# A change to a kernel

A Trainium2 kernel in raw Bass. Each change is traced through the code before it is run; then its result is given, and at the end why.

## The inputs

From the reference program:

~~~python
D_MODEL = 1024
BATCH = 1
SEQ = 256
DEPTH = 1
DEC_BATCH = 8
DEC_SEQ = 4
PAST_LEN = 2048
PAGE_SIZE = 128
D_MIX = D_MODEL
W_RWKV = D_MIX // 2
N_R = 64
H_R = W_RWKV // N_R
LORA_W = D_MODEL // 16
LORA_A = D_MODEL // 16
LORA_G = D_MODEL // 8
R_PROJ = 3 * W_RWKV + LORA_W + LORA_A + LORA_G
GN_EPS = 64e-5
W_GDN = D_MIX - W_RWKV
D_G = 128
H_G = W_GDN // D_G
GDN_CONV_DIM = 3 * W_GDN
CONV_W = 4
G_PROJ = GDN_CONV_DIM + W_GDN + 2 * H_G
P_TOT = R_PROJ + G_PROJ
GDN_CHUNK = 64
N_MEM = 256
H_X = 4
D_X = D_MODEL // H_X
N_EXPERTS = 32
TOP_K = 4
D_FF = D_MODEL
SWIGLU_LIMIT = 7.0
SWIGLU_ALPHA = 1.702
MOE_BLOCK = 128
RMS_EPS = 1e-6
kernel_name = 'hymba_rwkv7_gdn_memx_moe_step'
F32 = jnp.float32
~~~

The reference program's inputs, by name, type and shape:

~~~text
x_prompt: float32 [1, 256, 1024]
x_sample: float32 [8, 4, 1024]
mem_prompt: float32 [1, 256, 1024]
state_rwkv: float32 [1, 8, 8, 64, 64]
state_rwkv_shift: float32 [1, 8, 1792]
state_gdn: float32 [1, 8, 4, 128, 128]
state_gdn_conv: float32 [1, 8, 3, 1536]
cache_mem_k: float32 [1, 8, 256, 4, 256]
cache_mem_v: float32 [1, 8, 256, 4, 256]
norm_mix: float32 [1, 1024]
w_in: float32 [1, 1024, 3848]
mu_shift: float32 [1, 1792]
w0: float32 [1, 512]
w2_decay: float32 [1, 64, 512]
a0: float32 [1, 512]
a2_iclr: float32 [1, 64, 512]
g2_gate: float32 [1, 128, 512]
k_k: float32 [1, 512]
k_a: float32 [1, 512]
r_k: float32 [1, 8, 64]
lnx_w: float32 [1, 512]
lnx_b: float32 [1, 512]
conv_w: float32 [1, 4, 1536]
a_log: float32 [1, 4]
dt_bias: float32 [1, 4]
gdn_norm_w: float32 [1, 128]
w_out: float32 [1, 1024, 1024]
norm_cross: float32 [1, 1024]
norm_mem: float32 [1, 1024]
wq_x: float32 [1, 1024, 1024]
wk_x: float32 [1, 1024, 1024]
wv_x: float32 [1, 1024, 1024]
wo_x: float32 [1, 1024, 1024]
norm_ffn: float32 [1, 1024]
router_w: float32 [1, 1024, 32]
router_b: float32 [1, 32]
w1_e: float32 [1, 32, 1024, 2048]
b1_e: float32 [1, 32, 2048]
w2_e: float32 [1, 32, 1024, 1024]
b2_e: float32 [1, 32, 1024]
final_norm: float32 [1024]
~~~

## The kernel

This version passes the check below. Parts that the changes do not touch are left out, as marked.

~~~python
from contextlib import ExitStack
import concourse.bass as bass
from concourse import mybir
F32 = mybir.dt.float32
I32 = mybir.dt.int32
ALU = mybir.AluOpType
ACT = mybir.ActivationFunctionType
AXX = mybir.AxisListType.X
P = 128
D = 1024
KC = D // P
TP, NB, TS = 256, 8, 4
# ... lines 13 to 18 left out
R_PROJ = 3 * HR * NR + 256
# ... lines 20 to 30 left out
HX, DX = 4, 256
NE, TOPK = 32, 4
# ... lines 33 to 40 left out
        self.sem, self.n = sem, 0
# ... lines 42 to 61 left out
def build(nc, a, out):
    DEAD.clear()
    outer = ExitStack()
    with outer:
        def sb(st, name, shape, dt=F32, side="left"):
            return st.enter_context(nc.sbuf_tensor(name, shape, dt, side=side))
        ps = outer.enter_context(nc.psum_tensor("ps", [P, 8, 512], F32))
        ident = sb(outer, "ident", [P, P])
        ones = sb(outer, "ones", [P, P])
        x = sb(outer, "x", [P, 3, D])
# ... lines 72 to 81 left out
class Ahead:
    def __init__(self, nc, a, outer, sb):
        self.nc, self.a, self.outer, self.sb = nc, a, outer, sb
    def start(self):
        sem = semaphores(self.nc, self.outer, "ah")
# ... lines 87 to 89 left out
        self.wa = self.sb(self.outer, "wa", [P, KC, D], side="right")
# ... lines 91 to 99 left out
    def more(self):
        self.wb = self.sb(self.outer, "wb", [P, KC, D], side="right")
    def experts(self):
        self.wc, self.wd = (self.sb(self.outer, n, [P, HK, 2 * D], side="right") for n in ("wc1", "wd1"))
        self.w2 = self.sb(self.outer, "w2", [P, 2, HK, D], side="right")
        self.rw = self.big[:, 2304:2304 + KC * NE].rearrange("p (c e) -> p c e", c=KC)
        self.rb = self.big[:, 3542:3542 + NE]
# ... lines 107 to 109 left out
    def first_experts(self, sp):
# ... lines 111 to 115 left out
        for h in range(2):
            sp.dma_start(self.w2[:, h].unsqueeze(1), self.w2_d[h][:, 0:1]).then_inc(self.w2_in[h], 16)
        for h, w in enumerate((self.wc, self.wd)):
            sp.dma_start(w[:, :, :].unsqueeze(1), self.w1_d[h][:, 1:2]).then_inc(self.w1_in1[h], 16)
# ... lines 120 to 183 left out
def kv_views(kvb):
    return (kvb[:, 0:KC * NM].rearrange("p (n m) -> p n m", n=KC),
            kvb[:, KC * NM:KC * NM + 2 * D].rearrange("p (i n) -> p i n", i=2))
# ... lines 187 to 191 left out
        self.kind, self.i, self.group, self.at, self.n = kind, i, group, at, n
def pieces():
    cols, seq = [], []
    def group(c0, tiles):
        n = sum(min(P, w) for _, _, w in tiles)
        at = 0
# ... lines 198 to 200 left out
        cols.append((c0, n))
# ... lines 202 to 209 left out
def front(nc, a, out, sb, ps, ident, ones, x, g8, eps, m):
    with ExitStack() as st:
        sem = semaphores(nc, st, "in")
# ... lines 213 to 220 left out
        row = rc[0:1 + NB, 0:R_PROJ]
        prev, cvr, shr = rc[0:NS, 0:R_PROJ], rc[0:NB * NJ, 0:CONV], rc[NB * NJ:NS, 0:R_PROJ]
        h_tm = m.kvb[:, 0:3 * D].rearrange("p (i d) -> p i d", i=3)
        memx = rc[:, 0:2 * D].rearrange("p (i d) -> p i d", i=2)
# ... lines 225 to 244 left out
        def load_w(eng, g):
            c0, n = cols[g]
            eng.dma_start(wst[g % NG][:, :, 0:n], w_view[:, :, c0:c0 + n]).then_inc(w_in[g % NG], 16)
# ... lines 248 to 259 left out
        first = sb(st, "first", [P, 2, P])
# ... lines 261 to 285 left out
        with nc.Block() as block:
            @block.sync
            def _(sp):
# ... lines 289 to 321 left out
                sp.dma_start(out[3][0], row[0:1, :]).then_inc(stored, 16)
                sp.dma_start(out[9][0], row[1:1 + NB, :]).then_inc(stored, 16)
# ... lines 324 to 386 left out
            def _(pe):
# ... lines 388 to 528 left out
                def spread_norms(g):
# ... lines 530 to 532 left out
                    for i in range(HG):
                        r = slice(NS * i, NS * i + NS)
                        ins = nc.tensor.matmul(ps[:, 1 + i, 0:WV], first[r, g, :], nrm[r, g, 0:WV], start=True, stop=True,
# ... lines 536 to 586 left out
            def _(act):
# ... lines 588 to 622 left out
                for i, (_, n) in enumerate(TILES):
# ... lines 624 to 627 left out
                    nc.scalar.activation(stat[:n, i, 1:2], stat[:n, i, 0:1], ACT.Sqrt, bias=eps[:n, 0:1],
                                         scale=1.0 / D).then_inc(x_root, 1)
# ... lines 630 to 635 left out
                for t in range(len(seq)):
# ... lines 637 to 656 left out
                    elif t == 8:
# ... lines 658 to 661 left out
                        for i in range(2):
                            nc.scalar.activation(stat[:, i, 1:2], stat[:, i, 0:1], ACT.Sqrt, bias=eps[:, 0:1],
                                                 scale=1.0 / D).then_inc(mem_root, 1)
# ... lines 665 to 708 left out
                    elif t == 22:
# ... lines 710 to 712 left out
                        for i, b in enumerate((1, 2, 4, 5)):
                            n = min(512, R_PROJ - 512 * i)
                            ins = nc.scalar.copy(row[:, 512 * i:512 * i + n], ps[:1 + NB, b, 0:n])
# ... lines 716 to 741 left out
            def _(dve):
# ... lines 743 to 807 left out
                nc.vector.tensor_reduce(once[:, :], ident[:].rearrange("p (j t) -> p t j", j=4), AXX, ALU.add)
                d.step(dve, nc.vector.memset(sc[:, :, :], 0.0))
                nc.vector.tensor_copy(first[:, 0, :], over(once[:, 0], P))
                nc.vector.tensor_scalar(first[:, 1, :], over(once[:, 0], P), DG ** -0.5, None, ALU.mult)
# ... lines 812 to 863 left out
                nc.vector.tensor_reduce(m.bmask[:], bm4[:, :, :].rearrange("p m b -> p b m"), AXX, ALU.add)
# ... lines 865 to 940 left out
def over(ap, n, at=1):
    v = ap.unsqueeze(at)
    shape = list(v.shape)
    shape[at] = n
    return v.broadcast_to(shape)
class Inversion:
    def __init__(self, nc, ps, ident, m, sem, flats, own, mb, gmx, tinv, tinvg):
# ... lines 948 to 951 left out
        at = [mb[:, 0:U, 0, :], mb[:, U:2 * U, 0, :], gd]
        tr = [tinv[:, 0:U, :], tinv[:, U:2 * U, :], tg]
        gd_ok, cut, init, c_ok, tg_ok = sem("gd"), sem("cut"), sem("init"), sem("c_ok"), sem("tg_ok")
# ... lines 955 to 958 left out
        row = (2, 0, 1)
        steps = [(lv, g) for lv in range(1, LV) for g in row]
        order = [(kind, lv, g) for lv in range(1, LV) for kind in "XZ" for g in row]
# ... lines 962 to 968 left out
        def begin_cuts(pool, mb_ok, rows_done):
            for k, (lv, g) in enumerate(steps):
# ... lines 971 to 979 left out
                nc.gpsimd.tensor_tensor(ct[g], at[g], over(m.lv64[:, lv, :], U), ALU.mult).then_inc(c_ok, 1)
        def turn(g):
            nc.vector.transpose(tt[g], tr[g]).then_inc(t_ok[g], 1)
        def starts(dve):
            for g in range(NGR + 2):
                if g < NGR:
                    if g == 2:
                        dve.wait_ge(gd_ok, 2)
                    nc.vector.tensor_tensor(tr[g], at[g], over(m.lv64[:, 0, :], U), ALU.mult).then_inc(cut, 1)
                if 1 <= g <= NGR:
                    dve.wait_ge(cut, g)
                    nc.vector.tensor_tensor(tr[g - 1], over(m.id64[:, :], U), tr[g - 1], ALU.subtract).then_inc(init, 1)
# ... lines 992 to 1062 left out
        self.nc, self.ident, self.ps, self.hTm, self.kT, self.vtm = nc, ident, ps, hTm, kT, vtm
# ... lines 1064 to 1112 left out
def sample_step(nc, a, out, sb, ps, ident, ones, m):
    with ExitStack() as st:
        sem = semaphores(nc, st, "sa")
# ... lines 1116 to 1152 left out
        with nc.Block() as block:
# ... lines 1154 to 1172 left out
            def _(pool):
# ... lines 1174 to 1179 left out
                nc.gpsimd.tensor_tensor(sct[:, :, :], ati[:, :, :], over(m.lvl[:, 1, :], 3), ALU.mult).then_inc(ct_ok, 1)
# ... lines 1181 to 1303 left out
            def _(dve):
# ... lines 1305 to 1307 left out
                for q, dst in enumerate((mb, mk)):
                    dve.wait_ge(mm, q + 1)
                    nc.vector.tensor_tensor(dst[:, :, :, :].rearrange("p q j t -> p q (j t)"),
                                            ps[:, q, :].rearrange("p (q n) -> p q n", q=2),
                                            over(m.tr4[:, :, :].rearrange("p j t -> p (j t)"), 2), ALU.mult).then_inc(tm_ok, 1)
# ... lines 1313 to 1326 left out
                dch.step(dve, nc.vector.tensor_tensor(tinv[:, :, :], ati[:, :, :], over(m.lvl[:, 0, :], 3), ALU.mult))
                nc.vector.tensor_tensor(tinv[:, :, :], over(ident[:], 3), tinv[:, :, :], ALU.subtract).then_inc(in_ok, 1)
# ... lines 1329 to 1342 left out
                nc.vector.tensor_tensor(vm[:, :, :, :], over(vc, NB, 2), over(over(m.bmask[:, :], NR, 2), 2),
# ... lines 1344 to 1359 left out
                nc.vector.tensor_tensor(um[:, :, :, :], over(un[:, :, :], NB, 2), over(over(m.bmask[:, :], NR, 2), 2),
                                        ALU.mult).then_inc(um_ok, 1)
                dve.wait_ge(ug_ok, 1)
                nc.vector.tensor_tensor(ugm[:, :, :], over(ug[:, :], NB), over(m.bmask[:, :], DG, 2),
                                        ALU.mult).then_inc(ugm_ok, 1)
                for h in range(2):
                    nc.vector.tensor_tensor(sst[:, h], sst[:, h], over(m.glb[:, NB * h:NB * h + NB], DG, 2), ALU.mult)
# ... lines 1367 to 1377 left out
                nc.vector.tensor_tensor(mst[:, :, :, :], mst[:, :, :, :], over(m.plast[:, :, NCR:], NR, 3),
# ... lines 1379 to 1416 left out
def prompt_chunks(nc, out, sb, ps, ident, ones, m):
    with ExitStack() as st:
        sem = semaphores(nc, st, "pc")
# ... lines 1420 to 1439 left out
        order = ([("kt", 0), ("kt", 1), ("vt", 0), ("vt", 1)] + [("mb", c) for c in range(2)]
                 + [("row", 0), ("row", 1)] + [("gm", i, h) for i in range(2) for h in range(2)]
# ... lines 1442 to 1456 left out
        def products(pe):
            for i, q in enumerate(order):
# ... lines 1459 to 1465 left out
                if q[0] == "row":
# ... lines 1467 to 1500 left out
        def mask_products(dve):
            for q in by_dve:
                dve.wait_ge(pe_done, order.index(q) + 1)
                b = ps[:, bank[q], :]
                if q[0] == "row":
# ... lines 1506 to 1510 left out
                elif q[0] == "gm":
                    if q[1:] == (0, 0):
# ... lines 1513 to 1516 left out
                        dch.step(dve, nc.vector.tensor_tensor(dtm[:, :, 1, :], dt[:, :, :],
                                                              over(m.tri[:], NG), ALU.mult))
# ... lines 1519 to 1522 left out
                else:
                    u = PAIRS * q[1]
                    dst = mb if q[0] == "mb" else mk
                    nc.vector.tensor_tensor(dst[:, u:u + PAIRS], b.rearrange("p (u j t) -> p u j t", u=PAIRS, j=2),
                                            over(m.tr64h[:, :, :], PAIRS), ALU.mult).then_inc(v_done, 1)
# ... lines 1528 to 1622 left out
        with nc.Block() as block:
# ... lines 1624 to 1630 left out
            def _(pool):
                spread_rows(pool)
                inv.begin_cuts(pool, [(v_done, 1 + by_dve.index(("mb", 2 * g + 1))) for g in range(2)],
                               (pe_done, 1 + order.index(("row", 1))))
# ... lines 1635 to 1700 left out
            def _(dve):
# ... lines 1702 to 1705 left out
                for c in range(NCR):
# ... lines 1707 to 1724 left out
                    nc.vector.tensor_tensor(new, new, over(m.plast[:, :, c], NR, 2),
# ... lines 1726 to 1742 left out
def read_out(nc, out, sb, ps, ident, eps, m, ahead):
    with ExitStack() as st:
        sem = semaphores(nc, st, "ro")
# ... lines 1746 to 1754 left out
        with nc.Block() as block:
# ... lines 1756 to 1781 left out
            def _(dve):
                d.step(dve, nc.vector.tensor_reduce(mom[:, 0, :], y[:, :, :], AXX, ALU.add))
                d.step(dve, nc.vector.tensor_scalar(mom[:, 0, :], mom[:, 0, :], 1.0 / NR, None, ALU.mult))
                d.step(dve, nc.vector.tensor_tensor(y[:, :, :], y[:, :, :], over(mom[:, 0, :], NR, 2), ALU.subtract))
                d.step(dve, nc.vector.tensor_tensor(sqr, y[:, :, :], y[:, :, :], ALU.mult))
                nc.vector.tensor_reduce(mom[:, 1, :], sqr, AXX, ALU.add).then_inc(v_ok, 1)
                dve.wait_ge(v_ok, 1)
                d.step(dve, nc.vector.tensor_tensor(sqg, g[:, :, :], g[:, :, :], ALU.mult))
                nc.vector.tensor_reduce(mom[:, 3, 0:9], sqg, AXX, ALU.add).then_inc(v_ok, 1)
# ... lines 1791 to 1793 left out
                nc.vector.tensor_tensor(y[:, 0:16, :], y[:, 0:16, :], over(mom[:, 2, 0:16], NR, 2), ALU.mult).then_inc(
                    spread, 1)
                for q in range(4):
                    r, h = slice(NS * q, NS * q + NS), q % 2
                    ins = nc.vector.tensor_tensor(ye[r, :, 64 * h:64 * h + 64], y[r, 16:18, :],
                                                  over(mom[r, 2, 16:18], NR, 2), ALU.mult)
# ... lines 1800 to 1802 left out
                nc.vector.tensor_tensor(g[:, :, :], g[:, :, :], over(mom[:, 3, 0:9], DG, 2), ALU.mult).then_inc(gok, 1)
# ... lines 1804 to 1811 left out
                for p in range(PAIRS):
                    for h in range(2):
                        r = slice(64 * h, 64 * h + 64)
                        c0 = P * (p // 2) + 64 * (p % 2) + NS * h
                        ins = scaled(r, p, slice(TP, T), ps[r, 4, c0:c0 + NS])
# ... lines 1817 to 1849 left out
def attention(nc, a, out, ahead, sb, ps, ident, ones, x, g8, stat, eps, m):
    with ExitStack() as st:
        sem = semaphores(nc, st, "at")
        oT = ahead.oT = sb(ahead.outer, "oT", [P, KC, T])
        with ExitStack() as s0:
# ... lines 1855 to 1864 left out
            with ExitStack() as s1:
# ... lines 1866 to 1877 left out
                with nc.Block() as block:
# ... lines 1879 to 1948 left out
                    def _(act):
                        def square(k, i):
                            n = TILES[i][1]
                            nc.scalar.activation(junk[:n, D * (k % 2):D * (k % 2) + D], x[:n, i, :], ACT.Square,
# ... lines 1953 to 1971 left out
                        nc.scalar.activation(rstd[:, 2:3], ps[:, 7, 0:1], ACT.Sqrt, bias=eps[:, 0:1],
                                             scale=1.0 / D).then_inc(root_ok, 1)
                        act.wait_ge(sq_ok, 3)
                        nc.scalar.activation(rstd[:, 0:2], stat[:, 0:2, 0], ACT.Sqrt, bias=eps[:, 0:1],
                                             scale=1.0 / D).then_inc(root_ok, 1)
# ... lines 1977 to 1980 left out
                    def _(dve):
                        nc.vector.tensor_copy(rep4[:, :, :], over(ident[:NS, :NS], 4)).then_inc(rep_ok, 1)
# ... lines 1983 to 1986 left out
                        def keep(i, cs, done):
# ... lines 1988 to 1990 left out
                            nc.vector.tensor_tensor(hT[:, 0:cs, t0:t0 + n], src.rearrange("p (c t) -> p c t", c=cs),
                                                    over(g8[:, 1, 0:cs], n, 2), ALU.mult).then_inc(done, 1)
# ... lines 1993 to 2009 left out
def attend(nc, sb, ps, ident, qT, kT, v, oT, rstd, hT, qm, cache):
    with ExitStack() as st:
        sem = semaphores(nc, st, "ax")
# ... lines 2013 to 2027 left out
        with nc.Block() as block:
# ... lines 2029 to 2040 left out
            def _(pe):
# ... lines 2042 to 2091 left out
                for h in range(HX):
                    pe.wait_ge(t_ok, h + 1)
                    for dc in range(2):
                        for mt in range(2):
                            c0 = DX * h + P * dc
                            ins = nc.tensor.matmul(ps[:, out_bank[h], TP * dc:TP * dc + TP], v[:, mt, c0:c0 + P],
# ... lines 2098 to 2126 left out
            def _(dve):
                def largest(h):
                    dve.wait_ge(s_done, h + 1)
                    ch.step(dve, nc.vector.tensor_reduce(mx[:, 0, 2 * h:2 * h + 2],
                                                         ps[:, h, :].rearrange("p (i m) -> p i m", i=2), AXX, ALU.max,
# ... lines 2132 to 2134 left out
                def divide(h):
                    dve.wait_ge(e_ok, 2 * h + 2)
                    ch.step(dve, nc.vector.reciprocal(mx[:, 2, 2 * h:2 * h + 2], mx[:, 1, 2 * h:2 * h + 2]))
                    nc.vector.tensor_tensor(pr[:, 2 * h:2 * h + 2, :], pr[:, 2 * h:2 * h + 2, :],
                                            over(mx[:, 2, 2 * h:2 * h + 2], NM, 2), ALU.mult).then_inc(n_ok, 1)
# ... lines 2140 to 2161 left out
                ch.step(dve, nc.vector.tensor_reduce(smx[:, 0:1], ps[:, 7, 0:NM], AXX, ALU.max, negate=True))
# ... lines 2163 to 2202 left out
class Cache:
    def __init__(self, nc, a, sb, st, wb):
        sem = semaphores(nc, st, "ca")
        own = sb(st, "kvc", [P, 5, 2, D])
# ... lines 2207 to 2220 left out
CAP = 64
HK = 4
NQ = P
LIST = 2 * NE
def w1_view(a):
    return a["w1_e"][0].rearrange("e (h p c) n -> h p e c n", h=2, c=HK)
def load_w1(sp, a, ahead, h):
    w = (ahead.wa, ahead.wb)[h]
    sp.dma_start(w[:, :, :].rearrange("p (c g) n -> p c (g n)", g=2).unsqueeze(1),
                 w1_view(a)[h][:, 0:1]).then_inc(ahead.w1_in[h], 16)
def experts(nc, a, out, ahead, sb, ps, ident, ones, x, g8, stat, eps):
    with ExitStack() as st:
        sem = semaphores(nc, st, "mo")
        w2, w1_d, w2_d = ahead.w2, ahead.w1_d, ahead.w2_d
        w1 = [[w[:, :, :].rearrange("p (c g) n -> p c (g n)", g=2) for w in (ahead.wa, ahead.wb)],
              [w[:, :, :] for w in (ahead.wc, ahead.wd)]]
        w1_in, w2_in = [ahead.w1_in, ahead.w1_in1], ahead.w2_in
        gfx, big = ahead.gfx, ahead.big
        oT = ahead.oT
        early, later = (t[:, :, :].rearrange("p c t -> p (c t)") for t in (ahead.yT, oT))
        h_tm = early[:, 0:2 * D].rearrange("p (i d) -> p i d", i=2)
        part = early[:, 2 * D:2 * D + DX]
        code = big[:, 3976:3976 + 3 * NE].rearrange("p (i e) -> p i e", i=3)
# ... lines 2244 to 2256 stand in the diff
        offs = early[:, 2 * D + 96:2 * D + 108].rearrange("p (i e) -> p i e", i=3)
        y = later[:, 1024:1536]
# ... lines 2259 to 2265 stand in the diff
        th_ok, at_ok, y_ok = (sem(n) for n in ("th_ok", "at_ok", "y_ok"))
# ... lines 2267 to 2276 stand in the diff
        inverted, ended, grouped, last_in = (sem(n) for n in ("inverted", "ended", "grouped", "last_in"))
        whole = {0: x[:, 0, :], 1: x[:, 1, :], 2: xs}
        once4, group4 = x[:, 2, 0:NS], x[:, 2, P:2 * P].rearrange("p (j t) -> p j t", j=4)
        group_ok = sem("group_ok")
        ends = (0, 2, 1)
        last_bank = (6, 3, 0)
        UNITS = 48
        def as_w1(u):
            return slots[u % 5].rearrange("p (c n) -> p c n", c=HK)
        def as_w2(u):
            return slots[u % 5].rearrange("p (h c n) -> p h c n", h=2, c=HK)
# ... lines 2288 to 2292 left out
        def landed(more, u):
            first = sum(1 for v in range(5, u + 1) if v % 5 == u % 5)
            second = sum(1 for v in range(5, u + 1) if v % 5 == u % 5 and v in second_units)
            if u % 5 == 2:
                return 128 * more + 144 + 16 * first, 128 * more + 144 + 16 * second
            return 64 * more + 80 + 16 * first, 16 * second
# ... lines 2299 to 2308 left out
        def gather_tile(c, b, i, hs=range(2)):
            for h in hs:
                nc.tensor.matmul(ps[:, b + h, 0:4 * CAP], h_tm[:, i, P * (HK * h + c):P * (HK * h + c) + P],
                                 sel[:, i].rearrange("p e t -> p (e t)"), start=(i == 0), stop=False)
        def gather_samples(c, b):
            for j in range(4):
                r, m = slice(NS * j, NS * j + NS), CAP * (j % 2)
                ins = nc.tensor.matmul(ps[m:m + CAP, b + j // 2, 0:4 * CAP], hs[r, c, :],
# ... lines 2317 to 2323 left out
        def take_x(dst, c, b):
            nc.vector.tensor_tensor(dst, ps[:, b:b + 2, 0:4 * CAP].rearrange("p h (e t) -> p h e t", e=4),
                                    over(over(gfx[:, :, c], 4, 2), CAP, 3), ALU.mult).then_inc(xT_ok, 1)
        def select(tiles=range(3), done=None):
            for i in tiles:
                ins = nc.vector.tensor_tensor(sel[:, i], over(iota[:, :], 4), over(offs[:, i, :], CAP, 2),
                                              ALU.is_equal)
            ins.then_inc(sel_ok if done is None else done, 1)
        def weigh(e):
            for i in range(3):
                ins = nc.vector.tensor_scalar(gsel[:, i], over(iota[:, :], 2), off[:, i:i + 1],
                                              gate[:, i, e], ALU.is_equal, ALU.mult)
            ins.then_inc(g_ok, 1)
        def extra_rounds(eng):
            return eng.value_load(tab[0:1, LIST:LIST + 1], min_val=NE // 8 - 3, max_val=LIST // 8 - 4)
        with ExitStack() as rt:
# ... lines 2340 to 2344 left out
            sides = [slice(CAP * half, CAP * half + NE) for half in range(2)]
# ... lines 2346 to 2352 left out
            lg, mask = (room(2592 + 96 * j, 3, NE) for j in range(2))
            one, two = room(2784, 3, 4, NE), room(3168, 3, 2, NE)
            top, idf, sm = room(3360, 3, 8), room(3384, 3, 8), room(3408, 3, 2)
            mrep, hit = room(2048, 3, 4, NE), room(2432, 3, NE)
            lgT = big[:NE, 2560:2560 + NS]
# ... lines 2358 to 2368 left out
            shifted, ex, masked, counted, over_ok, ranked, hit_ok, listed = (
                sem(n) for n in ("shift", "exp", "mask", "count", "over", "rank", "hit", "list"))
            m_ok, gated, g_turned, spread, b2_in, tab_ok, bias_ok, xs_in = (
                sem(n) for n in ("m_ok", "gated", "g_turned", "spread", "b2_in", "tab_ok", "bias_ok", "xs_in"))
            pool_c, d = Count(sem("pool")), Count(sem("dve"))
            quarter = [slice(NS * j, NS * j + NS) for j in range(4)]
            first_bank = (6, 3, 6, 3)
            wo = ahead.wa
            halves = [(i, half) for i in range(2) for half in range(2)]
            def turned_at(i, c):
                t0, n = TILES[i]
                b, at = (7, NS * c) if i == 2 else (2 * i + c // 4, P * (c % 4))
                return ps[:, b, at:at + n]
            with nc.Block() as block:
                @block.sync
                def _(sp):
# ... lines 2385 to 2392 stand in the diff
                    def expert(k):
                        if isinstance(k, int):
                            return slice(k, k + 1)
                        return bass.ds(sp.value_load(tab[0:1, bass.ds(k, 1)], min_val=0, max_val=NE - 1), 1)
                    def next_w1(k, s):
                        e = expert(k + 2)
# ... lines 2399 to 2406 stand in the diff
                            sp.wait_ge((w2_half, w2_done)[h], k + 1)
                            sp.dma_start(w2[:, h].unsqueeze(1), w2_d[h][:, e]).then_inc(w2_in[h], 16)
                    for s in range(8):
                        next_w1(s, s)
                        next_w2(s)
                    sp.wait_ge(tab_ok, 1)
                    more = extra_rounds(sp)
                    with sp.Fori(0, more) as j:
                        for s in range(8):
                            next_w1(8 * j + 8 + s, s)
                            next_w2(8 * j + 8 + s)
                    def second_half(e, u, h):
                        sp.dma_start(as_w2(u)[:, h].unsqueeze(1), w2_d[h][:, e]).then_inc((slot_in, half_in)[h][u % 5], 16)
                    def first_half(e, u, h):
                        sp.dma_start(as_w1(u).unsqueeze(1), w1_d[h][:, e]).then_inc(slot_in[u % 5], 16)
                    for t in range(13):
                        k = 8 * more + 8 + t
                        e = expert(k + 1)
                        sp.wait_ge(w1_half, k + 1)
# ... lines 2426 to 2432 stand in the diff
                    k = 8 * more + 8 + 13
# ... lines 2434 to 2440 stand in the diff
                    sp.wait_ge(w2_done, k + 1)
                    for h in range(2):
                        second_half(e, unit(14, 2), h)
                    e = expert(k + 2)
                    sp.wait_ge(w1_half, k + 2)
                    u = unit(15, 2)
                    second_half(e, u, 0)
                    for j, done in enumerate((half_in[u % 5], last_in)):
                        cs = slice(2 * j, 2 * j + 2)
                        sp.dma_start(as_w2(u)[:, 1, cs].unsqueeze(1), w2_d[1][:, e, cs]).then_inc(done, 16)
                    sp.wait_ge(w1_done, k + 2)
# ... lines 2452 to 2466 left out
                def _(pool):
# ... lines 2468 to 2473 left out
                    step(nc.gpsimd.iota(iota[:, :], [[1, CAP]], 0, 0, allow_small_or_imprecise_dtypes=True))
                    step(nc.gpsimd.iota(lists[:, 0, :], [[-NE, 4]], 0, 1, allow_small_or_imprecise_dtypes=True))
                    nc.gpsimd.memset(base[:, 0:NE], 1.0).then_inc(placed, 1)
# ... lines 2477 to 2481 left out
                def _(pe):
# ... lines 2483 to 2494 left out
                    def logits(i):
                        for c in range(KC):
# ... lines 2497 to 2502 left out
                            ins = nc.tensor.matmul(ps[:, 4, NE * i:NE * i + NE], hT[:, c, P * i:P * i + P], rw[:, c, :],
                                                   start=(c == 0), stop=(c == KC - 1))
                        ins.then_inc(logits_done, 1)
                    def sample_logits():
                        pe.wait_ge(kept_s, 1)
                        for c in range(KC):
                            ins = nc.tensor.matmul(ps[:NE, 6, 0:NS], rw[:, c, :], hT[:, c, TP:T], start=(c == 0),
                                                   stop=(c == KC - 1))
                        ins.then_inc(logits_done, 1)
                    def turn_logits():
                        pe.wait_ge(lgT_ok, 1)
                        for j, r in enumerate(quarter):
                            ins = nc.tensor.matmul(ps[r, 6, 2 * NE:3 * NE], lgT, ident[:NE, :NE], start=True, stop=True,
# ... lines 2516 to 2520 left out
                    def rank(i, j, first, last):
                        lhs = ones[:, :] if j < i else stri4.rearrange("p j t -> p (j t)") if i == 2 else stri
                        n = NS if i == j == 2 else P
                        return nc.tensor.matmul(ps[:, i, 0:NE], lhs, mask[:n, j, :], start=first, stop=last)
                    def route():
# ... lines 2526 to 2591 left out
                        for j in range(3):
                            for half in range(2):
                                ins = nc.tensor.matmul(ps[sides[half], 2, P * j:P * j + P], gate[:, j, :], ident[:], start=True,
                                                       stop=True, tile_position=(0, CAP * half))
# ... lines 2596 to 2603 left out
                    def combine(i, b):
                        if i == 2:
                            for j in (0, 2, 1, 3):
                                r = slice(CAP * (j // 2), CAP * (j // 2) + CAP)
                                ins = nc.tensor.matmul(ps[NS * j:NS * j + NS, b, 0:DX], gT[r, 2, NS * j:NS * j + NS],
                                                       y[r, DX * (j % 2):DX * (j % 2) + DX], start=True, stop=True,
                                                       tile_position=(CAP * (j // 2), NS * j))
                        else:
                            for half in range(2):
                                r = slice(CAP * half, CAP * half + CAP)
# ... lines 2614 to 2617 left out
                        if t is None:
                            return (w1[s % 2], [(sem, 64 * j + 16 * p + 16) for sem in w1_in[s % 2]],
                                    w2, [(sem, 16 * k + 16) for sem in w2_in])
                        u = [unit(t, part) for part in range(3)]
                        return ([as_w1(u[0]), as_w1(u[1])], [(slot_in[v % 5], landed(j, v)[0]) for v in u[:2]],
                                as_w2(u[2]), [((slot_in, half_in)[h][u[2] % 5], landed(j, u[2])[h]) for h in range(2)])
                    def first_product(j, o, s, t):
                        k, first = 8 * j + 8 * o + s, o == 0 and s == 0
                        xe, p = expert_x(s), 4 * o + s // 2
                        wu, w1_ok, _, _ = weights(j, o, s, t)
                        if s % 4 == 0:
                            pe.wait_ge(xT_ok, k + 4)
# ... lines 2630 to 2641 stand in the diff
                                for g in range(2):
                                    for half in range(2):
                                        c0 = D * g + 512 * half
                                        ins = nc.tensor.matmul(ps[CAP * half:CAP * half + CAP, g, :], xe[:, h, c, :],
                                                               wu[h][:, c, c0:c0 + 512], start=False,
                                                               stop=(h == 1 and c == HK - 1))
                            if h == 0:
                                ins.then_inc(w1_half, 1)
                            if h == 0 and first:
                                pe.wait_ge(hit_ok, 1)
                                nc.tensor.matmul(ps[:, 6, 0:2 * NE], ones[:], hit[:, 1:3, :].rearrange("p j m -> p (j m)"),
                                                 start=True, stop=True).then_inc(listed, 1)
                        ins.then_inc(w1_done, 1)
                    def additions(j, o, s, more_x):
                        k, first = 8 * j + 8 * o + s, o == 0 and s == 0
                        pe.wait_ge(y_ok, k + 1)
                        if first:
                            pe.wait_ge(b2_in, 32)
                            pe.wait_ge(tab_ok, 1)
                        combine(0, 6)
                        if more_x:
                            pe.wait_ge(sel_ok, 2 * j + 2 * o + s // 4 + 2)
                            pe.wait_ge(xT_ok, k + 4)
# ... lines 2665 to 2678 left out
                    def second_part(wd, actT, b, h, cs):
                        for c in cs:
                            for half in range(2):
                                ins = nc.tensor.matmul(ps[CAP * half:CAP * half + CAP, b, :], actT[:, c, h, :],
# ... lines 2683 to 2743 left out
                def _(act):
                    def root(i, src, bias):
                        nc.scalar.activation(rstd[:, i:i + 1], src, ACT.Sqrt, bias=bias, scale=1.0 / D).then_inc(root_ok, 1)
# ... lines 2747 to 2784 left out
                    nc.scalar.copy(mrep, over(mask, 4, 2)).then_inc(m_ok, 1)
# ... lines 2786 to 2828 left out
                    def root(at):
# ... lines 2830 to 2833 left out
                        nc.scalar.activation(stat[:, i, 1:2], ps[:, 2, 0:1] if i == 2 else stat[:, i, 0:1], ACT.Sqrt,
                                             bias=eps[:, 0:1], scale=1.0 / D).then_inc(rooted, 1)
# ... lines 2836 to 2840 left out
                    root(2)
                @block.vector
                def _(dve):
                    def add(i, b, done=None):
                        v, w = ((xs, ps[:, b, 0:DX]) if i == 2 else
                                (x[:, i, :].rearrange("p (h d) -> p h d", h=2), ps[:, b:b + 2, :]))
                        nc.vector.tensor_tensor(v, v, w, ALU.add).then_inc(add_ok if done is None else done, 1)
                    def listed_at(k):
                        if isinstance(k, int):
                            return slice(k, k + 1)
                        return bass.ds(dve.value_load(tab[0:1, bass.ds(k, 1)], min_val=0, max_val=NE - 1), 1)
                    def codes(e):
# ... lines 2853 to 2858 stand in the diff
                        nc.vector.tensor_scalar(hg[:, :], ps[:, 0, :], LIMIT, None, ALU.min).then_inc(hg_ok, 1)
                        nc.vector.tensor_scalar(hl[:, :], ps[:, 1, :], LIMIT, -LIMIT, ALU.min, ALU.max)
                        if more_x:
                            dve.wait_ge(cmb_done, 3 * k + 1)
                            add(0, 6)
                        dve.wait_ge(th_ok, k + 1)
                        nc.vector.scalar_tensor_tensor(hg[:, :], th[:, :], 1.0, hg[:, :], ALU.add, ALU.mult).then_inc(
                            glu_ok, 1)
                        dve.wait_ge(glu_ok, k + 1)
                        nc.vector.scalar_tensor_tensor(hl[:, :], hl[:, :], 1.0, hg[:, :], ALU.add, ALU.mult).then_inc(
                            act_ok, 1)
                        if not more_x:
                            dve.wait_ge(cmb_done, 3 * k + 1)
                            add(0, 6)
                        dve.wait_ge(cmb_done, 3 * k + 2)
                        add(1, 6 if more_x else 3)
                        dve.wait_ge(cmb_done, 3 * k + 3)
                        add(2, 0)
                        dve.wait_ge(gt_done, k + 1)
                        nc.vector.tensor_copy(gT[:, :, :].rearrange("p i t -> p (i t)"), ps[:, 1, 0:3 * P]).then_inc(
                            gt_ok, 1)
                        if more_x:
                            dve.wait_ge(gath_done, k + 5)
# ... lines 2882 to 2887 stand in the diff
                            weigh(e)
                        if more_x:
                            nc.vector.tensor_scalar(offs[:, :, s % 4], codes(listed_at(k + 8)), base_of(k + 8), None,
                                                    ALU.subtract).then_inc(offs_ok, 1)
                        if more_x and s % 4 == 3:
                            dve.wait_ge(offs_ok, k + 1)
                            select()
                    def add_half(k):
                        i, half = halves[k]
                        v = x[:, i, 512 * half:512 * half + 512]
                        nc.vector.tensor_tensor(v, v, ps[:, k, :], ALU.add).then_inc(added, 1)
                    def keep(i, b, cs, done):
# ... lines 2900 to 2902 left out
                        nc.vector.tensor_tensor(hT[:, cs, t0:t0 + n], ps[:, b, 0:n * k].rearrange("p (c t) -> p c t", c=k),
                                                over(g8[:, 3, cs], n, 2), ALU.mult).then_inc(done, 1)
                    def logit(i, src):
                        return nc.vector.scalar_tensor_tensor(lg[:, i, :], src, rstd[:, i:i + 1], rb, ALU.mult, ALU.add)
                    def choose(of, tiles):
# ... lines 2908 to 2914 left out
                        d.step(dve, nc.vector.tensor_tensor(one[:, of], over(over(iota[:, 0:NE], TOPK), len(tiles)),
                                                            over(idf[:, of, 0:TOPK], NE, 3), ALU.is_equal))
                        nc.vector.tensor_tensor(top[:, of, 4:8], top[:, of, 0:4], over(top[:, of, 0], 4, 2),
# ... lines 2918 to 2920 left out
                    def coded(of):
                        dve.wait_ge(masked, 1)
                        d.step(dve, nc.vector.scalar_tensor_tensor(code[:, of, :], ps[:, of, 0:NE], 1.0, mask[:, of], ALU.add,
                                                                   ALU.mult))
                        d.step(dve, nc.vector.tensor_scalar(offs[:, of, :], code[:, of, 0:4], 1.0, None, ALU.subtract))
                    nc.vector.tensor_copy(rep4, over(ident[:NS, :NS], 4)).then_inc(rep_ok, 1)
                    dve.wait_ge(summed, 1)
                    add_half(0)
                    dve.wait_ge(summed, 2)
                    add_half(1)
                    dve.wait_ge(summed, 4)
                    add_half(2)
                    dve.wait_ge(summed, 5)
                    v = x[:NS, 2, :].rearrange("p (h d) -> p h d", h=2)
                    nc.vector.tensor_tensor(v, v, ps[:NS, 5:7, :], ALU.add).then_inc(added, 1)
# ... lines 2936 to 2944 stand in the diff
                    dve.wait_ge(root_ok, 2)
                    nc.vector.reciprocal(rstd[:, 0::2], rstd[:, 0::2]).then_inc(inv_ok, 1)
                    dve.wait_ge(inv_ok, 1)
                    dve.wait_ge(ahead.rt_in, 48)
                    dve.wait_ge(logits_done, 1)
                    nc.vector.tensor_copy(lgT, ps[:NE, 6, 0:NS]).then_inc(lgT_ok, 1)
                    dve.wait_ge(placed, 1)
                    d.step(dve, nc.vector.tensor_scalar(lists[:, 1, :], lists[:, 0, :], 0.0, None, ALU.is_ge))
                    d.step(dve, nc.vector.tensor_reduce(q[:, Q_OFF:Q_OFF + 1], lists[:, 1, :], AXX, ALU.add))
                    d.step(dve, nc.vector.scalar_tensor_tensor(q[:, Q_E:Q_E + 1], q[:, Q_OFF:Q_OFF + 1], -float(NE),
                                                               lists[:, 0, 0:1], ALU.mult, ALU.add))
                    nc.vector.tensor_scalar(q[:, Q_OFF:Q_OFF + 1], q[:, Q_OFF:Q_OFF + 1], float(CAP), None, ALU.mult)
                    d.step(dve, nc.vector.tensor_scalar(q[:, Q_E:Q_E + 1], q[:, Q_E:Q_E + 1], float(NE), None, ALU.add))
                    dve.wait_ge(logits_done, 2)
                    logit(0, ps[:, 4, 0:NE])
                    dve.wait_ge(lg_turned, 1)
                    d.step(dve, logit(2, ps[:, 6, 2 * NE:3 * NE]))
# ... lines 2962 to 2974 left out
                    d.step(dve, logit(1, ps[:, 4, NE:2 * NE]))
                    choose(slice(1, 2), (1,))
                    dve.wait_ge(masked, 2)
                    dve.wait_ge(ranked, 2)
                    coded(slice(1, 3))
                    select((1, 2))
                    nc.vector.tensor_scalar(off[:, :], code[:, :, 0], 1.0, None, ALU.subtract).then_inc(off_ok, 1)
                    dve.wait_ge(ex, 1)
                    d.step(dve, nc.vector.tensor_reduce(sm[:, :, 0], top[:, :, 4:8], AXX, ALU.add))
                    d.step(dve, nc.vector.reciprocal(sm[:, :, 1], sm[:, :, 0]))
                    d.step(dve, nc.vector.tensor_tensor(top[:, :, 4:8], top[:, :, 4:8], over(sm[:, :, 1], 4, 2), ALU.mult))
                    d.step(dve, nc.vector.tensor_tensor(one, one, over(top[:, :, 4:8], NE, 3), ALU.mult))
                    d.step(dve, nc.vector.tensor_tensor(two, one[:, :, 0:2, :], one[:, :, 2:4, :], ALU.add))
                    nc.vector.tensor_tensor(gate[:, :, :], two[:, :, 0, :], two[:, :, 1, :], ALU.add).then_inc(gated, 1)
                    for c in range(2):
                        dve.wait_ge(gath_done, c + 1)
                        take_x(new_x(4 + c), c, first_bank[c])
                    dve.wait_ge(counted, 1)
                    nc.vector.tensor_tensor(q[:, Q_OVER:Q_OVER + 1], ps[:, 5, 0:1], q[:, Q_OFF:Q_OFF + 1],
                                            ALU.is_gt).then_inc(over_ok, 1)
                    d.step(dve, nc.vector.tensor_scalar(offs[:, :, :], code[:, :, 4:8], 1.0, None, ALU.subtract))
                    for c in range(2, 4):
                        dve.wait_ge(gath_done, c + 1)
                        take_x(new_x(4 + c), c, first_bank[c])
                    select()
                    dve.wait_ge(counted, 2)
                    d.step(dve, nc.vector.tensor_copy(q[:, Q_POS:Q_POS + 2], ps[:, 5, 0:2]))
                    d.step(dve, nc.vector.tensor_scalar(q[:, 6:7], q[:, Q_OVER:Q_OVER + 1], -1.0, -1000.0, ALU.add,
                                                        ALU.mult))
                    nc.vector.tensor_scalar(q[:, 7:8], q[:, Q_POS + 1:Q_POS + 2], 1.0 / 8, NE / 8 - 1 + 7.0 / 16,
                                            ALU.mult, ALU.add)
                    d.step(dve, nc.vector.tensor_tensor(q[:, Q_POS:Q_POS + 1], q[:, Q_POS:Q_POS + 1], q[:, 6:7], ALU.add))
                    nc.vector.tensor_scalar(q[:, 5:6], q[:, Q_OFF:Q_OFF + 1], 5.0 * CAP, None, ALU.subtract)
                    d.step(dve, nc.vector.tensor_scalar(hit[:, 0, :], iota[:, 0:NE], q[:, Q_POS:Q_POS + 1], None,
                                                        ALU.is_equal))
                    nc.vector.tensor_scalar(hit[:, 1, :], hit[:, 0, :], q[:, Q_E:Q_E + 1], None, ALU.mult)
                    nc.vector.tensor_scalar(hit[:, 2, :], hit[:, 0, :], q[:, 5:6], None, ALU.mult).then_inc(hit_ok, 1)
                    nc.vector.tensor_copy(tab[0:1, LIST + 1:LIST + 2], q[0:1, 7:8])
                    nc.vector.tensor_scalar(tab[0:1, LIST:LIST + 1], q[0:1, 7:8], 2.0, None, ALU.subtract)
                    nc.vector.tensor_copy(tab[0:1, 0:NE], iota[0:1, 0:NE])
                    dve.wait_ge(listed, 1)
# ... lines 3016 to 3021 stand in the diff
                        item(0, 0, s, True)
                    dve.wait_ge(tab_ok, 1)
                    more = extra_rounds(dve)
                    with dve.Fori(0, more) as j:
                        for s in range(8):
                            item(j, 1, s, True)
                    for s in range(8):
                        item(more, 1, s, True)
                    for s in range(8):
                        item(more, 2, s, s < 4)
                    nc.vector.tensor_reduce(once4, ident[:].rearrange("p (j t) -> p t j", j=4), AXX, ALU.add).then_inc(
                        group_ok, 1)
                    dve.wait_ge(group_ok, 1)
                    nc.vector.tensor_copy(group4, over(once4, 4)).then_inc(group_ok, 1)
# ... lines 3036 to 3045 left out
_INS = ['x_prompt', 'x_sample', 'mem_prompt', 'state_rwkv', 'state_rwkv_shift', 'state_gdn', 'state_gdn_conv',
# ... lines 3047 to 3049 left out
        'norm_ffn', 'router_w', 'router_b', 'w1_e', 'b1_e', 'w2_e', 'b2_e', 'final_norm']
_OUTS = [(1, TP, D), (NB, TS, D),
# ... lines 3052 to 3060 left out
    arrays, ins, outs = {}, {}, []
# ... lines 3062 to 3064 left out
        ins[name] = nc.dram_tensor(f"in_{name}_dram", arr.shape, _mybir.dt.from_np(arr.dtype),
                                   kind="ExternalInput").ap()
# ... lines 3067 to 3071 left out
~~~

## The check

Each version is built for the chip and then run in the instruction-level simulator with its race detector on. The run must end, and the outputs must be finite and agree with the reference within bounds. A version can fail by a data race, a semaphore race, a deadlock, NaN or inf, wrong values, a read of memory that it has not written, or a refusal by the build. The simulator fills memory that was never written with NaN and refuses most reads of bytes that still belong to an earlier tile.

## Change 1, to the kernel above

~~~diff
--- before.py
+++ after.py
@@ -2244,13 +2244,14 @@
         gate = early[:, 2 * D:2 * D + 3 * NE].rearrange("p (i e) -> p i e", i=3)
         tab = sb(st, "tab", [1, LIST + 2], I32)
         base, iota = big[:, 3848:3912], big[:, 3912:3976]
-        pick = early[:, 2 * D + P:2 * D + 2 * P].rearrange("p (r t) -> p r t", r=2)
         xeT = big[:, 0:2048].rearrange("p (a b h t) -> p a b h t", a=4, b=4, h=2)
         hg, hl, th = (big[:, 2048 + 512 * j:2560 + 512 * j] for j in range(3))
         xs = big[:, 3584:3840]
         sel = x[:, 2, 0:768].rearrange("p (i e t) -> p i e t", i=3, e=4)
         hs = x[:, 2, 768:1024].rearrange("p (c m) -> p c m", c=HK)
-        b1 = later[0:CAP + 2, 0:1024].rearrange("p (s n) -> p s n", s=2)
+        b1 = later[:, 0:512]
+        fold = later[:, 512:576]
+        bias_pick = later[:, 576:832].rearrange("p (s r t) -> p s r t", s=2, r=2)
         gsel = later[:, 1536:1920].rearrange("p (i r t) -> p i r t", i=3, r=2)
         gT = later[:, 1920:2304].rearrange("p (i t) -> p i t", i=3)
         off = early[:, 2 * D + 112:2 * D + 115]
@@ -2259,7 +2260,7 @@
         slots = [w.rearrange("p c n -> p (c n)") for w in (w1[0] + [w2[:, :, :, :].rearrange("p h c n -> p (h c) n")] + w1[1])]
         slot_in = [*ahead.w1_in, w2_in[0], *ahead.w1_in1]
         half_in = [sem(f"half_in{u}") for u in range(2)] + [w2_in[1]] + [sem(f"half_in{u}") for u in range(3, 5)]
-        b1_in = [sem(f"b1_in{s}") for s in range(2)]
+        b1_in, pick_ok, fold_ok = sem("b1_in"), sem("pick_ok"), sem("fold_ok")
         w1_half, w2_half = sem("w1_half"), sem("w2_half")
         w1_done, cmb_done, gath_done, gt_done, at_done, w2_done = (
             sem(n) for n in ("w1_done", "cmb_done", "gath_done", "gt_done", "at_done", "w2_done"))
@@ -2267,10 +2268,7 @@
         hg_ok, act_ok, add_ok, sel_ok, xT_ok, g_ok, gt_ok, glu_ok, off_ok, offs_ok = (
             sem(n) for n in ("hg_ok", "act_ok", "add_ok", "sel_ok", "xT_ok", "g_ok", "gt_ok", "glu_ok", "off_ok",
                              "offs_ok"))
-        b1_d = a["b1_e"][0].rearrange("e (g r n) -> g r e n", g=2, n=512)
-        def load_b1(sp, e, s):
-            for g in range(2):
-                sp.dma_start(b1[CAP * g:CAP * g + 2, s].unsqueeze(1), b1_d[g][:, e]).then_inc(b1_in[s], 16)
+        b1_d = a["b1_e"][0].rearrange("e (g r n) -> g e r n", g=2, n=512)
         gf, gf4, fy4 = w1[1][0][:, 0, 0:D], w1[1][0][:, 1, 0:DX], w1[1][0][:, 1, DX:2 * DX]
         fy = [h_tm[:, 0, :], h_tm[:, 1, :], fy4]
         gf_in, normed, stored, squared, rooted = (sem(n) for n in ("gf_in", "normed", "stored", "squared", "rooted"))
@@ -2385,8 +2383,10 @@
                     ahead.first_experts(sp)
                     sp.wait_ge(summed, 6)
                     load_w1(sp, a, ahead, 0)
-                    for s in range(2):
-                        load_b1(sp, slice(s, s + 1), s)
+                    for g in range(2):
+                        for half in range(2):
+                            at = 2 * NE * g + NE * half
+                            sp.dma_start(b1[at:at + NE], b1_d[g][:, half]).then_inc(b1_in, 16)
                     sp.wait_ge(y_ok, 1)
                     for half in range(2):
                         sp.dma_start(y[sides[half], :], a["b2_e"][0][:, 512 * half:512 * half + 512]).then_inc(b2_in, 16)
@@ -2399,8 +2399,6 @@
                         for h in range(2):
                             sp.wait_ge((w1_half, w1_done)[h], k + 1)
                             sp.dma_start(w1[s % 2][h].unsqueeze(1), w1_d[h][:, e]).then_inc(w1_in[s % 2][h], 16)
-                            if h == 0:
-                                load_b1(sp, e, s % 2)
                     def next_w2(k):
                         e = expert(k + 1)
                         for h in range(2):
@@ -2426,7 +2424,6 @@
                         for h in range(2):
                             second_half(e, unit(t + 1, 2), h)
                         e = expert(k + 2)
-                        load_b1(sp, e, t % 2)
                         for h in range(2):
                             sp.wait_ge((w1_done, w2_done)[h], k + 1)
                             first_half(e, unit(t + 2, h), h)
@@ -2434,7 +2431,6 @@
                     e = expert(k + 2)
                     sp.wait_ge(w1_half, k + 1)
                     first_half(e, unit(15, 0), 0)
-                    load_b1(sp, e, 1)
                     sp.wait_ge(w1_done, k + 1)
                     first_half(e, unit(15, 1), 1)
                     e = expert(k + 1)
@@ -2630,12 +2626,14 @@
                         if not first:
                             pe.wait_ge(add_ok, 3 * k)
                         pe.wait_ge(gt_ok, k + 1)
-                        pe.wait_ge(b1_in[s % 2], 128 * j + 32 * p + 32)
+                        pe.wait_ge(pick_ok, k + 1)
+                        if first:
+                            pe.wait_ge(b1_in, 64)
                         for g in range(2):
-                            r = slice(CAP * g, CAP * g + 2)
+                            r = slice(2 * NE * g, 2 * NE * g + 2 * NE)
                             for half in range(2):
-                                ins = nc.tensor.matmul(ps[CAP * half:CAP * half + CAP, g, :], pick[r, half, :],
-                                                       b1[r, s % 2, :], start=True, stop=False)
+                                ins = nc.tensor.matmul(ps[CAP * half:CAP * half + CAP, g, :], bias_pick[r, s % 2, half, :],
+                                                       b1[r, :], start=True, stop=False)
                         for h in range(2):
                             pe.wait_ge(*w1_ok[h])
                             for c in range(HK):
@@ -2853,6 +2851,9 @@
                         return code[:, :, e].rearrange("p i o -> p (i o)")
                     def base_of(k):
                         return base[:, k:k + 1] if isinstance(k, int) else base[:, bass.ds(k, 1)]
+                    def choose_bias(e, s):
+                        row = fold.rearrange("p (r e) -> p r e", r=2)[:, :, e]
+                        nc.vector.tensor_copy(bias_pick[:, s], row.broadcast_to([P, 2, CAP])).then_inc(pick_ok, 1)
                     def item(j, o, s, more_x):
                         k = 8 * j + 8 * o + s
                         dve.wait_ge(w1_done, k + 1)
@@ -2882,6 +2883,7 @@
                             take_x(new_x(s), s % 4, 3)
                         if more_x or s < 7:
                             e = listed_at(k + 1)
+                            choose_bias(e, (s + 1) % 2)
                             nc.vector.tensor_scalar(off[:, :], codes(e), base_of(k + 1), None,
                                                     ALU.subtract).then_inc(off_ok, 1)
                             dve.wait_ge(off_ok, k + 2)
@@ -2936,9 +2938,6 @@
                     keep(0, 0, slice(0, 4), kept0)
                     keep(0, 1, slice(4, 8), kept0)
                     keep(2, 7, slice(0, KC), kept_s)
-                    for half in range(2):
-                        r = slice(CAP * half, CAP * half + CAP)
-                        nc.vector.tensor_copy(pick[r, :, :], over(ident[r, CAP * half:CAP * half + 2], CAP, 2))
                     dve.wait_ge(sq_ok, 3)
                     nc.vector.tensor_scalar(stat[:, 1, 1:2], stat[:, 1, 0:1], 1.0 / D, RMS_EPS, ALU.mult,
                                             ALU.add).then_inc(bias_ok, 1)
@@ -3016,6 +3015,9 @@
                     nc.vector.tensor_copy(tab[0:1, NE:LIST], ps[0:1, 6, 0:NE])
                     nc.vector.tensor_scalar(base[:, NE:LIST], ps[:, 6, NE:2 * NE], 5.0 * CAP + 1.0, None,
                                             ALU.add).then_inc(tab_ok, 1)
+                    nc.vector.tensor_reduce(fold, ident[:].rearrange("p (j t) -> p t j", j=2), AXX, ALU.add).then_inc(fold_ok, 1)
+                    dve.wait_ge(fold_ok, 1)
+                    choose_bias(slice(0, 1), 0)
                     dve.wait_ge(off_ok, 1)
                     weigh(slice(0, 1))
                     for s in range(8):
~~~

### Trace

1. The hunks in order.
 - Views: `pick` (in `early`) goes. `b1` becomes `later[:, 0:512]`, `fold` is `later[:, 512:576]`, and `bias_pick` is `later[:, 576:832]`, shape [P, 2, 2, 64].
 - Semaphores: the pair `b1_in` becomes one, and `pick_ok` and `fold_ok` are new.
 - `b1_d` is re-viewed as `g e r n`, and `load_b1` goes.
 - SP prologue: four DMAs of [32, 512] into `b1`, each adding 16 to `b1_in`.
 - SP `next_w1`, the 13-trip tail and the last tail: the `load_b1` calls go.
 - PE `first_product`: it waits on `pick_ok` at `k + 1` and, when first, on `b1_in` at 64. The bias matmuls contract 64 rows into banks 0 and 1.
 - DVE: `choose_bias` is defined and called in `item`. The construction of `pick` goes. `fold` and the first `choose_bias` are added after the `tab_ok` increment.

2. Do the new views overlap a neighbour? `b1` takes columns 0–511, `fold` 512–575 and `bias_pick` 576–831 (2*2*64 = 256). `y` starts at 1024, `gsel` at 1536 and `gT` at 1920. The old `b1` held 0–1023, so all the new views lie in its former columns, now over 128 partitions. No overlap.

3. Does the `b1` load reach `oT` bytes that are still being read? The four DMAs stand after `sp.wait_ge(summed, 6)` and `load_w1`, where the old loads into the same columns stood. `fold` and `bias_pick` are written by DVE after `counted`, `logits_done` and the `listed` wait. The PE work behind `counted` and `listed` comes after the output product in PE's program, and the Trainium skill's TensorE page states that MATMULs complete in program order. Closed.

4. Is every `b1` row loaded? g=0, half=0 gives partitions 0–31; half=1 gives 32–63; g=1 gives 64–95 and 96–127. `b1_d[g][:, half]` is [32 experts, 512]. Four DMAs of 16 total 64, and the wait is `pe.wait_ge(b1_in, 64)`, the full sum. Only these DMAs increment it. Closed.

5. Does the selection pick the right row? `ident[:].rearrange("p (j t) -> p t j", j=2)` reduced over j gives `fold[p, t]` = 1 where p mod 64 = t. With `r=2`, `row[p, r]` = `fold[p, 32r + e]`, so `bias_pick[p, s, half, :]` is 1 at p mod 64 = 32*half + e. On rows 64g to 64g+63 exactly one partition, 64g + 32*half + e, is 1, and it holds `b1_d[g][e, half]`. The output is `ps[64*half : 64*half + 64, g, :]`. Both operands start at partition 0 or 64, a legal row tile, and 512 fp32 columns fill one bank. The values are right.

6. Is `fold` read before it lands? `tensor_reduce(...).then_inc(fold_ok, 1)` is followed by `dve.wait_ge(fold_ok, 1)`. The VectorE page says the drain alone does not protect such a read; this semaphore does.

7. Can `choose_bias` in `item` overwrite a slot in use? Item k writes slot (s+1)%2, last read by the first product of item k−1. Item k began with `dve.wait_ge(w1_done, k + 1)`, which that product precedes. For k=0 slot 1 has no reader yet. A middle trip, s=7 in a loop body, writes slot 0 for the next s=0; the body has eight items, so parity holds. At the last item `more_x or s < 7` is false and nothing needs the slot. Closed for both slots.

8. Do the `pick_ok` counts match? The prologue gives 1, and item k adds the one for k+1. `first_product` k needs k+1. The totals agree, provided that the prologue increment can occur before product 0.

9. Can it? On DVE the printed order is: `hit_ok` increment; the first three writes of `tab`; `dve.wait_ge(listed, 1)`; the copy from `ps[0:1, 6, 0:NE]`; the `base` write with `tab_ok`; the `fold` reduction; `choose_bias(slice(0, 1), 0)`, which makes `pick_ok` 1. So `pick_ok` becomes 1 only after `listed` is 1.

10. Who increments `listed`? In `first_product`, with `first` true: `pe.wait_ge(pick_ok, k + 1)` with k=0 means 1; then the bias matmuls; then the h=0 products; then `if h == 0 and first: pe.wait_ge(hit_ok, 1)` and the matmul into `ps[:, 6, 0:2 * NE]` with `.then_inc(listed, 1)`. That matmul writes the very bytes DVE copies after its wait. So `listed` becomes 1 only after PE has passed the `pick_ok` wait.

11. Could another increment break the cycle? `choose_bias` is called at two places: the prologue and `item`. The `item` calls come after the prologue on the same DVE stream, and `item(0, 0, 0, True)` also waits for `w1_done` 1, which comes after the bias matmuls. `pick_ok` is new and every change to it is in the diff. `listed` could be raised elsewhere only in unprinted lines. The printed producer is the matmul whose result the waiter needs, so an earlier increment would have let DVE read bank 6 before its data existed.

12. Was the old order free of this? The removed wait was on `b1_in[s % 2]`, raised by SP DMAs, and `pick` was built long before, beside `keep(2, 7, ...)`. The remaining wait `gt_ok` at 1 is not met by `item` 0 either, since that follows `w1_done`; its first increment must come from the omitted routing lines, after `gated`, which DVE raises before its `listed` wait. So the new edge alone closes the loop.

13. Ranking. PE stands at `pick_ok` ≥ 1 and DVE at `listed` ≥ 1, each holding the increment the other needs. This does not depend on timing or data, since every run makes the first product. The other accesses traced are ordered, and nothing met earlier gives a wrong value, a bad operand or unwritten memory. The forecast is a deadlock at the first expert's first product.

Verdict before the run: it deadlocks (chance of passing: 3 in 100).

### Result

The version deadlocked.

~~~text
DeadlockException: Deadlock detected!
simulate(): machine quiescent with 29 timeline(s) still parked — deadlock:
  core 0 I-12531: parked on SemWait { wait: SyncWait { sync_type: semaphore, id: 96, ant_name: Some("barrier_Pool_Activation_PE_DVE_SP_gather"), wait_mode: sem_ge_imm, wait_value: Some(4), wait_reg: None }, receive_overhead_ns: 8 }
  core 0 I-4848: parked on SemWait { wait: SyncWait { sync_type: semaphore, id: 208, ant_name: Some("mo_w1_half"), wait_mode: sem_ge_imm, wait_value: Some(1), wait_reg: None }, receive_overhead_ns: 0 }
  core 0 I-6320: parked on SemWait { wait: SyncWait { sync_type: semaphore, id: 210, ant_name: Some("mo_pick_ok"), wait_mode: sem_ge_imm, wait_value: Some(1), wait_reg: None }, receive_overhead_ns: 12 }
  core 0 I-9465: parked on SemWait { wait: SyncWait { sync_type: semaphore, id: 197, ant_name: Some("mo_hg_ok"), wait_mode: sem_ge_imm, wait_value: Some(1), wait_reg: None }, receive_overhead_ns: 8 }
[cut]
~~~

## Trying a fix

Steps 9, 10 and 13 found this: I-6320 is parked on mo_pick_ok at 1, PE's first wait; the cut message prints no listed wait. A repair must raise pick_ok before DVE waits for listed. Directly before that wait, step 3's ordering still protects oT.

~~~diff
--- before.py
+++ after.py
@@ -3012,11 +3012,11 @@
                     nc.vector.tensor_scalar(tab[0:1, LIST:LIST + 1], q[0:1, 7:8], 2.0, None, ALU.subtract)
                     nc.vector.tensor_copy(tab[0:1, 0:NE], iota[0:1, 0:NE])
+                    nc.vector.tensor_reduce(fold, ident[:].rearrange("p (j t) -> p t j", j=2), AXX, ALU.add).then_inc(fold_ok, 1)
+                    dve.wait_ge(fold_ok, 1)
+                    choose_bias(slice(0, 1), 0)
                     dve.wait_ge(listed, 1)
                     nc.vector.tensor_copy(tab[0:1, NE:LIST], ps[0:1, 6, 0:NE])
                     nc.vector.tensor_scalar(base[:, NE:LIST], ps[:, 6, NE:2 * NE], 5.0 * CAP + 1.0, None,
                                             ALU.add).then_inc(tab_ok, 1)
-                    nc.vector.tensor_reduce(fold, ident[:].rearrange("p (j t) -> p t j", j=2), AXX, ALU.add).then_inc(fold_ok, 1)
-                    dve.wait_ge(fold_ok, 1)
-                    choose_bias(slice(0, 1), 0)
                     dve.wait_ge(off_ok, 1)
                     weigh(slice(0, 1))
~~~

The selection now needs only `ident`, `fold` and earlier waits, so `pick_ok` reaches 1 without `listed`, and PE can go on to its `hit_ok` wait, whose increment already precedes the moved lines. Counts and sizes stay the same. The main risk is a second fault in the first product or in later items that the deadlock hid, or an unprinted reader of the reused columns; the trace found neither, so a pass is likely. Chance of passing: 87 in 100.

The patched version passed the check.

The passing run confirms that `pick_ok` no longer depends on `listed`; the patched version was not run on a chip. The patch cures the fault by moving three statements, adds no wait and keeps all of the change. "PE's first wait" holds only for `pick_ok`: `pe.wait_ge(gt_ok, k + 1)` stands before it. "A repair must raise pick_ok" is too strict: making PE raise `listed` before its `pick_ok` wait would break the cycle too, since the `hit_ok` increment precedes the `listed` wait on DVE. No other printed place needs mending.

## Why change 1 failed

The rule is from the code: a wait must not precede, on its engine, the increment on which its producer depends. Before the change, `pick` was built early and PE waited on `b1_in[s % 2]`, raised by SP loads. A chip would hang as well: the Trainium skill's page on debugging hangs names an unsatisfiable set of semaphore waits as a cause.

The trace in hindsight. The forecast was right. Steps 9 and 10 decided it, and step 11 looked for another source. The counts recompute: four loads of 16 give 64, `bias_pick` is 256 columns, and three `tab` writes precede the `listed` wait in the failing version.

Step 12 rested on omitted lines for the first `gt_ok` increment. The result settles that: PE was parked at `pick_ok`, past `pe.wait_ge(gt_ok, k + 1)`. Step 11's unseen raise of `listed` is also excluded for `listed` reaching 1 early, since DVE would then have raised `pick_ok`.

The patched version leaves the layout, `b1` loads and row selection of steps 2 to 5 as they were, and its pass bears them out in the check. In step 3, the `listed` wait no longer stands before the first writes of `fold` and `bias_pick`; `counted` and `logits_done` still do. That the output product precedes the work behind `counted` on PE rests on lines left out, in step 3 and in the fix alike.

To carry over. When a change makes one engine wait for an increment of another, list every wait that stands before that increment on the other engine, and check that none of them needs, directly or through a third engine, an increment which the first engine makes only after its new wait.
